# A change to a kernel

A Trainium2 kernel in raw Bass. Each change is traced through the code before it is run; then its result is given, and at the end why.

## The inputs

From the reference program:

~~~python
D_MODEL = 1024
BATCH = 1
SEQ = 1024
DEPTH = 1
DEC_BATCH = 8
DEC_SEQ = 1
PAST_LEN = 8192
PAGE_SIZE = 128
N_META = 16
MIX_WIDTH = D_MODEL
CONV_CH = MIX_WIDTH // 2
CONV_WIDTH = 3
RET_HEADS = 4
QK_DIM = (MIX_WIDTH // 2) // RET_HEADS
V_DIM = (MIX_WIDTH // 2) // RET_HEADS
RET_WIDTH = RET_HEADS * V_DIM
CHUNK = 128
D_FF = 4 * D_MODEL
ROPE_BASE = 10000.0
EPS = 1e-6
IN_WIDTHS = (CONV_CH, CONV_CH, CONV_CH, RET_HEADS * QK_DIM, RET_HEADS * QK_DIM, RET_WIDTH, RET_WIDTH)
IN_TOTAL = sum(IN_WIDTHS)
SPLITS = tuple(int(s) for s in np.cumsum(IN_WIDTHS)[:-1])
kernel_name = "hymba_conv_retention_decode_step"
_drawn_inputs = setup_inputs
def setup_inputs(seed: int = 0) -> dict:
    key = jax.random.key(seed)
    ks = jax.random.split(key, 16)
    f32 = jnp.float32
    return {
        "x_prompt": jax.random.normal(ks[0], (BATCH, SEQ, D_MODEL), f32),
        "x_sample": jax.random.normal(ks[1], (DEC_BATCH, DEC_SEQ, D_MODEL), f32),
        "cache_conv": jax.random.normal(ks[2], (DEPTH, DEC_BATCH, CONV_WIDTH - 1, CONV_CH), f32),
        "state_ret": 0.5 * jax.random.normal(ks[3], (DEPTH, DEC_BATCH, RET_HEADS, QK_DIM, V_DIM), f32),
        "meta_tokens": jax.random.normal(ks[4], (N_META, D_MODEL), f32),
        "norm_mix": 1.0 + 0.02 * jax.random.normal(ks[5], (DEPTH, D_MODEL), f32),
        "w_in": jax.random.normal(ks[6], (DEPTH, D_MODEL, IN_TOTAL), f32) * D_MODEL ** -0.5,
        "conv_w": jax.random.normal(ks[7], (DEPTH, CONV_WIDTH, CONV_CH), f32) * CONV_WIDTH ** -0.5,
        "w_out": jax.random.normal(ks[8], (DEPTH, MIX_WIDTH, D_MODEL), f32) * MIX_WIDTH ** -0.5,
        "norm_mlp": 1.0 + 0.02 * jax.random.normal(ks[9], (DEPTH, D_MODEL), f32),
        "w_up": jax.random.normal(ks[10], (DEPTH, D_MODEL, D_FF), f32) * D_MODEL ** -0.5,
        "w_down": jax.random.normal(ks[11], (DEPTH, D_FF, D_MODEL), f32) * D_FF ** -0.5,
        "norm_final": 1.0 + 0.02 * jax.random.normal(ks[12], (D_MODEL,), f32),
    }
def setup_inputs(seed=0):
    import zlib
    import numpy as np
    out = dict(_drawn_inputs(seed))
    spreads = {}
    factors = {'norm_mlp': 3.573, 'norm_final': 2.859}
    for name, (base, spread) in spreads.items():
        noise = np.random.default_rng([zlib.crc32(name.encode()), seed]).standard_normal(out[name].shape)
        drawn = base * np.exp(spread * noise) if base else spread * noise
        out[name] = __import__('jax').numpy.asarray(drawn.astype(out[name].dtype))
    for name, factor in factors.items():
        out[name] = (out[name] * factor).astype(out[name].dtype)
    return out
~~~

## The kernel

This version passes the check below. Parts that the changes do not touch are left out, as marked.

~~~python
from contextlib import ExitStack
import concourse.bass as bass
import numpy as np
from concourse import mybir
from concourse.alu_op_type import AluOpType as ALU
F32 = mybir.dt.float32
F32R = mybir.dt.float32r
ACT = mybir.ActivationFunctionType
P = 128
D = 1024
META = 16
SEQ = 1024
SAMPLES = 8
# ... lines 14 to 18 left out
KT = D // P
PROMPT = META + SEQ
COLS = PROMPT + SAMPLES
XT = -(-COLS // P)
LAST = COLS - (XT - 1) * P
TAIL = PROMPT - (XT - 1) * P
NT = 3
TW = (COLS - META) // NT
START = [META + TW * t for t in range(NT)]
INUNITS = 6
CH = D // 2
SCALE = float(DK) ** -0.5
U0, C0, B0, Q0, K0, V0, G0 = (4 * i for i in range(7))
# ... lines 32 to 41 stand in the diff
TQ = HALF // 2
SEQ_OUT = [(n, l) for n in range(KT) for l in ((0, 1) if n < 4 else (1, 0))]
GROUPS = len(SEQ_OUT)
A_OP = ((0, 0), 1, (0, 1), 2, 0, (1, 1), 3)
BANK = (0, 1, 0, 1, 2, 1, 2)
STARTS = (True, True, False, False, True, False, False)
UNITS = DFF // P // 2
# ... lines 49 to 59 left out
FIRST_AT = (2, 3, 4, 6)
def cols(half):
    c0 = META + HALF * half
    return c0, c0 + HALF
def mid_step(n):
    return {0: {4: 0}, 1: {1: 1, 4: 2}, 2: {1: 3, 4: 4}, 3: {1: 5, 4: 6}}[n]
def wide(t, first=0):
# ... lines 67 to 73 stand in the diff
AHEAD = {}
for _wi in range(5, 10):
    for _i in range(7):
        AHEAD.setdefault(min(28 + (28 * (_wi - 5) + 4 * _i) // 5 + 1, 55), []).append((_wi, _i))
FINAL = [(l, c, c + P) for l in range(2) for c in (0, P)] + [(0, 256, 384), (None, 496, HALF), (0, 384, 496), (1, 256, 384), (1, 384, 496)]
REST = 5
def chunk_step(half):
    return half - 15 if 15 <= half <= 15 + XT else None
def tok(i):
    return P * i, min(P * i + P, COLS)
def program(nc, io):
    ctx = ExitStack()
    with ctx:
        place = [16512]
        def at(name, shape, dt, offset):
            return nc.alloc_sbuf_tensor_at(name, [P, *shape], dt, offset=offset)
# ... lines 90 to 94 left out
        def sem(name):
            return ctx.enter_context(nc.semaphore(name))
        W4 = 4 * COLS
        a = region(2 * KT * W4)
        x_hi = at("x_hi", [KT, COLS], F32R, a)
        x_lo = at("x_lo", [KT, COLS], F32R, a + KT * W4)
        y = region(KT * W4)
        wv_hi = at("wv_hi", [KT, CH], F32R, y)
        wv_lo = at("wv_lo", [KT, CH], F32R, y + KT * CH * 4)
        y_raw = at("y_raw", [KT, COLS], F32, y)
        y_lo = at("y_lo", [KT, COLS], F32R, y)
        hid = at("hid", [KT, COLS], F32, a + KT * W4)
        o = region(XT * CH * 4 + 4 * W4)
# ... lines 108 to 113 stand in the diff
        y_hi = at("y_hi", [KT, 2, HALF], F32R, o)
        w = region(4 * 4096)
        w_raw = at("w_raw", [4, 1024], F32, w)
        w2 = region(4 * 4096)
        w_both = at("w_both", [2, 2, 1024], F32R, w2)
        w_hi, w_lo = w_both[:, :, 0, :], w_both[:, :, 1, :]
        rstd_at = region(W4)
        rstd_b = at("rstd_b", [COLS], F32, rstd_at)
        t = region(3 * W4 + XT * P * 4 + 2 * 4096)
        x_raw = at("x_raw", [3, D], F32, t)
        cu = at("cu", [COLS], F32, t)
        u_n = at("u_n", [COLS], F32, t + W4)
        o_tok = at("o_tok", [XT, P], F32, t + 2 * W4)
        q_dec = at("q_dec", [COLS], F32, t + 2 * W4 + XT * P * 4)
        state = at("state", [SAMPLES, P], F32, t + 3 * W4 + XT * P * 4)
        v_bc = at("v_bc", [SAMPLES, P], F32, t + 3 * W4 + XT * P * 4 + 4096)
# ... lines 130 to 136 stand in the diff
        s_msk = at("s_msk", [2, P], F32, w + 3 * 4096 + 1024)
        v_tail = at("v_tail", [P], F32, w + 3 * 4096 + 2048)
        o_smp = at("o_smp", [P], F32, w + 3 * 4096 + 2560)
        q_smp = at("q_smp", [SAMPLES, SAMPLES], F32, w + 3 * 4096 + 3072)
        S = at("S", [P], F32, region(512))
        mask = at("mask", [HEADS, P], F32, region(2048))
        dec = at("dec", [HEADS, P], F32, region(2048))
        hsc = at("hsc", [HEADS, 8], F32, region(128))
        ident_at = region(512)
        ident = at("ident", [P], F32, ident_at)
        ones = at("ones", [P], F32, region(512))
        prm = at("prm", [PROWS], F32, region(4 * PROWS))
        small = at("small", [104], F32, region(416))
        eps = small[:, 0:1]
        ssq_x, std_x, rstd_x = small[:, 1:10], small[:, 10:19], small[:, 19:28]
# ... lines 152 to 181 left out
        a1 = at("a1", [4, HALF], F32, o2)
# ... lines 183 to 202 left out
        def hid_half(n, l):
            return hid[:, n, META + HALF * l:META + HALF * l + HALF]
        def gain_at(n):
            return prm[:, GMLP + n:GMLP + n + 1]
        def acc(n, which):
            row, half = ACC[n][which]
# ... lines 209 to 214 stand in the diff
        bank = [pair[i // 2][:, i % 2, :] for i in range(8)]
        MAIN = bank[0:3]
        O_B, SC_B, KT_B, S_B, SMP_B = bank[3:8]
        XT_B = [(bank[3], bank[4]), (bank[5], bank[6])]
        x_in = [sem(f"x_in{i}") for i in range(3)]
        raw_in = [sem(f"raw_in{i}") for i in range(4)]
        ident_in, mix_in, prm_in, tab_in, rope_in = sem("ident_in"), sem("mix_in"), sem("prm_in"), sem("tab_in"), sem("rope_in")
        vs_out, state_in, vbc_in, gain_in = sem("vs_out"), sem("state_in"), sem("vbc_in"), sem("gain_in")
        state_out, S_out, conv_out = sem("state_out"), sem("S_out"), sem("conv_out")
# ... lines 224 to 233 stand in the diff
        score_done, masked, ktok_ready = sem("score_done"), sem("masked"), sem("ktok_ready")
        o_done, o_read, Sinc_done, S_ready = sem("o_done"), sem("o_read"), sem("Sinc_done"), sem("S_ready")
        std_ready, o_normed, yT_done, y_ready = sem("std_ready"), sem("o_normed"), sem("yT_done"), sem("y_ready")
        ksmp_ready, state_dec, state_new = sem("ksmp_ready"), sem("state_dec"), sem("state_new")
        smp_done, smp_read, qsmp_set, qsmp_ready = sem("smp_done"), sem("smp_read"), sem("qsmp_set"), sem("qsmp_ready")
        silu_done, vtail_ready = sem("silu_done"), sem("vtail_ready")
        yhi_done, ylo_done = sem("yhi_done"), sem("ylo_done")
        ctail_done, ctailT_done, crows_ready = sem("ctail_done"), sem("ctailT_done"), sem("crows_ready")
        xs_done, h_done, hsq_done, ssq_done = sem("xs_done"), sem("h_done"), sem("hsq_done"), sem("ssq_done")
        sum_done, std2_done, r_moved, rstd2_done, r_in = sem("sum_done"), sem("std2_done"), sem("r_moved"), sem("rstd2_done"), sem("r_in")
        one_done, t1_done, t2_done, t3_done, t4_done = sem("one_done"), sem("t1_done"), sem("t2_done"), sem("t3_done"), sem("t4_done")
        op_high, op_low = [sem(f"op_high{i}") for i in range(7)], [sem(f"op_low{i}") for i in range(7)]
        h_saved = [sem(f"h_saved{n}") for n in range(KT)]
        up_in, up_sums, up_high, up_ready = [sem("up_in0"), sem("up_in1")], sem("up_sums"), sem("up_high"), sem("up_ready")
        up_done, s1_done, x_copied, up_read = sem("up_done"), sem("s1_done"), sem("x_copied"), sem("up_read")
        up_scaled, mid_set, mid_sums = sem("up_scaled"), sem("mid_set"), sem("mid_sums")
        first_saved, rest_saved = [sem(f"first_saved{i}") for i in range(2)], [sem(f"rest_saved{i}") for i in range(2)]
        c22_saved, c21_saved = [sem(f"c22_saved{i}") for i in range(2)], [sem(f"c21_saved{i}") for i in range(2)]
        dn_in, dn_sums, dn_high, dn_ready = [sem("dn_in0"), sem("dn_in1")], sem("dn_sums"), sem("dn_high"), sem("dn_ready")
        dn_done, dn_read = sem("dn_done"), sem("dn_read")
        mid_in, mid_high, mid_ready = [sem(f"mid_in{j}") for j in range(7)], sem("mid_high"), sem("mid_ready")
        h_back, closed, gathered = [sem(f"h_back{i}") for i in range(4)], sem("closed"), sem("gathered")
        fT_done, fsq_done, fstd_done, frstd_done, f_ready = (sem(n) for n in (
            "fT_done", "fsq_done", "fstd_done", "frstd_done", "f_ready"))
        dve_own, passed = sem("dve_own"), sem("passed")
        def stores(passes, parity):
            return 16 * ((passes + 1 - parity) // 2)
        def wait_alone(engine, semaphore, value):
            engine.wait_ge(semaphore, value)
            engine.sem_inc(passed, 1)
# ... lines 264 to 281 left out
        def unit(slot, ktiles):
            return w_raw[:, slot, :].rearrange("p (k n) -> p k n", k=ktiles)
        block = ctx.enter_context(nc.Block())
        @block.sync
        def _(sp):
            def load_x(i):
                if i >= 3:
                    sp.wait_ge(xlo_done, 2 * (i - 2))
                    sp.wait_ge(ssqx_done, i - 2)
                s = i % 3
                if i == 0:
                    sp.dma_start(x_raw[META:P, s, :], xp[0:P - META, :]).then_inc(x_in[s], 16)
                elif i == XT - 1:
                    sp.dma_start(x_raw[0:TAIL, s, :], xp[SEQ - TAIL:SEQ, :]).then_inc(x_in[s], 16)
                    sp.dma_start(x_raw[TAIL:LAST, s, :], xs.rearrange("b s d -> (b s) d")).then_inc(x_in[s], 16)
                else:
                    sp.dma_start(x_raw[:, s, :], xp[P * i - META:P * i - META + P, :]).then_inc(x_in[s], 16)
            load_x(0)
            sp.dma_start(ident[:, :], io["ident"]).then_inc(ident_in, 16)
# ... lines 301 to 436 left out
            sp.dma_start(gain_f[:, :], io["norm_final"].unsqueeze(0).to_broadcast([P, D])).then_inc(gain_in, 16)
# ... lines 438 to 454 left out
        def _(pool):
            g = nc.gpsimd
            def gain(slot, loaded, gtile, ktiles=KT, k0=0):
                pool.wait_ge(raw_in[slot], loaded)
                wt = unit(slot, ktiles)
                gb = prm[:, gtile + k0:gtile + k0 + ktiles].unsqueeze(2).to_broadcast([P, ktiles, 1024 // ktiles])
                g.tensor_tensor(wt, wt, gb, ALU.mult).then_inc(w_gained, 1)
            pool.wait_ge(prm_ready, 1)
# ... lines 463 to 472 stand in the diff
                    if n + 2 < INUNITS:
                        gain((n + 2) % 3, raw_loaded_in(h, n + 2), GMIX)
                    elif not last:
                        gain((n + 2) % 3, raw_loaded_in(h + 1, n + 2 - INUNITS), GMIX)
# ... lines 477 to 483 stand in the diff
                    if n == 1:
                        pool.wait_ge(rot_added, 6 * h + 6)
                        pool.wait_ge(tab_in, 48)
                        full = (XT - 1) * P
                        g.tensor_tensor(q_dec[:, 0:full].rearrange("p (c i) -> p c i", i=P),
                                        q_rot[:, 0:full].rearrange("p (c i) -> p c i", i=P),
                                        dec[:, bass.ds(h, 1), :].to_broadcast([P, XT - 1, P]), ALU.mult)
                        g.tensor_tensor(q_dec[:, full:full + TAIL].unsqueeze(1), q_rot[:, full:full + TAIL].unsqueeze(1),
                                        dec[:, bass.ds(h, 1), 0:TAIL], ALU.mult).then_inc(q_ready, 1)
                    if n == 2:
                        for t in range(NT):
                            pool.wait_ge(main_read, G_HEAD * h + (G_IN + NT * n + t + 1))
                            a0, a1 = unit_cols(n, t)
                            g.tensor_tensor(u_n[:, a0:a1], u_n[:, a0:a1], rstd_b[:, a0:a1], ALU.mult).then_inc(u_ready, 1)
                    if n == 4:
                        pool.wait_ge(conv_done, h + 1)
                        yc = y_raw[:, bass.ds(h, 1), META:COLS]
                        g.tensor_tensor(yc, yc, rstd_b[:, META:COLS].unsqueeze(1), ALU.mult).then_inc(gate_ready, 1)
# ... lines 502 to 504 left out
            def residual(n):
                g.tensor_tensor(hid[:, n, META:COLS], x_hi[:, n, META:COLS], x_lo[:, n, META:COLS], ALU.add).then_inc(xs_done, 1)
            def up_sum(u, i):
# ... lines 508 to 520 left out
                if i == 0:
                    g.tensor_tensor(sums[0][:, :], a21, a22, ALU.add).then_inc(up_sums, 1)
                elif i == 1:
                    pool.wait_ge(up_sums, 4 * u + 1)
                    g.tensor_tensor(sums[1][:, :], sums[0][:, :], a11, ALU.subtract).then_inc(up_sums, 1)
                elif i == 2:
                    g.tensor_tensor(sums[2][:, :], a21, a11, ALU.subtract).then_inc(up_sums, 1)
                else:
                    pool.wait_ge(up_sums, 4 * u + 2)
                    g.tensor_tensor(sums[3][:, :], a12, sums[1][:, :], ALU.subtract).then_inc(up_sums, 1)
            pool.wait_ge(main_done, G_OUT)
# ... lines 532 to 534 left out
            pool.wait_ge(w_ready, U_OUT + KT)
# ... lines 536 to 538 left out
            pool.wait_ge(main_done, G_OUT + GROUPS)
# ... lines 540 to 543 left out
            def down_sum(wi):
# ... lines 545 to 552 left out
                g.tensor_tensor(dn_s[0][:, :, :], a21, a22, ALU.add).then_inc(dn_sums, 1)
                pool.wait_ge(dn_sums, 4 * wi + 1)
                g.tensor_tensor(dn_s[1][:, :, :], dn_s[0][:, :, :], a11, ALU.subtract).then_inc(dn_sums, 1)
                g.tensor_tensor(dn_s[2][:, :, :], a11, a21, ALU.subtract).then_inc(dn_sums, 1)
                pool.wait_ge(dn_sums, 4 * wi + 2)
                g.tensor_tensor(dn_s[3][:, :, :], a12, dn_s[1][:, :, :], ALU.subtract).then_inc(dn_sums, 1)
            def down_low(wi, i):
                n = dn_slot(wi)
                src = dn_raw[wi % 2][:, 2 * A_OP[i][0] + A_OP[i][1], :, :] if i in (0, 2, 5) else dn_s[A_OP[i]][:, :, :]
                pool.wait_ge(dn_high, 7 * wi + i + 1)
                g.tensor_tensor(dn_lo[n][i][:, :, :], src, dn_hi[n][i][:, :, :], ALU.subtract).then_inc(dn_ready, 1)
# ... lines 564 to 567 left out
            def close(q):
                b, n, ts = DN[q]
                c0, c1 = TQ * ts[0], TQ * (ts[-1] + 1)
                for which, seen in ((2, 1), (1, 2), (3, 5)):
                    pool.wait_ge(dn_read, 7 * q + (seen if q >= NW else 7))
                    c = acc(n, which)[:, c0:c1]
                    g.tensor_tensor(c, c, a1[:, n, c0:c1], ALU.add).then_inc(closed, 1)
# ... lines 575 to 588 left out
        def _(act):
            s = nc.scalar
            def high(slot, dst_slot, used, dst=w_hi):
                if used is not None:
                    act.wait_ge(main_done, used)
                s.activation(dst[:, dst_slot, :], w_raw[:, slot, :], ACT.Copy).then_inc(w_high, 1)
            act.dma_start(x_raw[0:META, 0, :], meta).then_inc(x_in[0], 16)
            act.dma_start(prm_raw[GMIX:GMIX + KT, :], io["norm_mix"].rearrange("l (k p) -> (l k) p", p=P)).then_inc(mix_in, 16)
            act.dma_start(prm_raw[GMLP:GMLP + KT, :], io["norm_mlp"].rearrange("l (k p) -> (l k) p", p=P)).then_inc(prm_in, 16)
            act.dma_start(prm_raw[CW:CW + 12, :], io["conv_w"].rearrange("l r (c p) -> (l r c) p", p=P)).then_inc(prm_in, 16)
# ... lines 599 to 610 stand in the diff
                if i > 1:
                    x_high(i)
                if i == 0:
                    act.wait_ge(prm_t, 1)
                    s.activation(prm[:, 0:KT], SMP_B[:, 0:KT], ACT.Copy).then_inc(prm_ready, 1)
                    x_high(0)
# ... lines 617 to 623 stand in the diff
                act.wait_ge(x_in[i % 3], 16 * (i // 3 + 1) + 16 * (i % 3 == 0) + 16 * (i == XT - 1))
                s.activation(q_dec[0:rows, 0:D], x_raw[0:rows, i % 3, :], ACT.Square, accum_out=ssq_x[0:rows, i:i + 1]).then_inc(ssqx_done, 1)
                act.wait_ge(ssqx_done, i + 1)
# ... lines 627 to 635 stand in the diff
                    c = step - 1
                    rows = P if c < XT - 1 else TAIL
                    act.wait_ge(o_done, 9 * h + c + 1)
                    s.activation(o_tok[0:rows, c, :], O_B[0:rows, 0:P], ACT.Copy)
                    s.activation(O_B[0:rows, P:2 * P], O_B[0:rows, 0:P], ACT.Square, accum_out=ms_o[0:rows, c:c + 1]).then_inc(o_read, 1)
                    act.wait_ge(o_read, 9 * h + c + 1)
                if step < XT:
                    c = step
                    rows = P if c < XT - 1 else TAIL
                    kd = KDEC if c < XT - 1 else KDECT
                    wait_alone(act, score_done, 9 * h + c + 1)
                    s.activation(k_tok[0:rows, c % 2, :], KT_B[0:rows, 0:P], ACT.Copy,
                                 scale=hsc[0:rows, bass.ds(h, 1), kd:kd + 1].rearrange("p a b -> p (a b)")).then_inc(ktok_ready, 1)
            def y_high(parts, l):
                c0, c1 = cols(l)
                for k0, k1 in parts:
                    ins = s.activation(y_hi[:, k0:k1, l, :], y_raw[:, k0:k1, c0:c1], ACT.Copy)
                ins.then_inc(yhi_done, 1)
            def head(h, last):
                for n in range(INUNITS):
# ... lines 656 to 659 left out
                    high((n + 1) % 3 if n + 1 < INUNITS else 0, (n + 1) % 2, G_HEAD * h + (G_IN + NT * n))
                    for t in range(NT):
# ... lines 662 to 664 left out
                        if j == 4:
                            act.wait_ge(rot_added, 6 * h + 3)
                            s.activation(k_smp, k_rot[:, PROMPT:COLS], ACT.Copy, scale=SCALE).then_inc(ksmp_ready, 1)
                            s.activation(v_tail[0:TAIL, :].unsqueeze(1), v[0:TAIL, XT - 1:XT, bass.ds(h * P, P)], ACT.Copy).then_inc(vtail_ready, 1)
                        if j == 5:
                            wait_alone(act, state_in, 16 * h + 16)
                            s.activation(state[:, :, :], state[:, :, :], ACT.Copy,
                                         scale=hsc[:, bass.ds(h, 1), GAM:GAM + 1].rearrange("p a b -> p (a b)")).then_inc(state_dec, 1)
                        if j == 6:
                            act.wait_ge(rot_added, 6 * h + 6)
                            act.wait_ge(qsmp_set, 1)
                            s.activation(q_smp[:, :, :].rearrange("p a b -> p (a b)")[:, 0:SAMPLES * SAMPLES:SAMPLES + 1],
                                         q_rot[:, PROMPT:COLS], ACT.Copy).then_inc(qsmp_ready, 1)
# ... lines 678 to 682 left out
                        if j == 12:
                            act.wait_ge(smp_done, h + 1)
                            s.activation(o_smp[0:SAMPLES, :], SMP_B[0:SAMPLES, 0:P], ACT.Copy)
                            s.activation(SMP_B[0:SAMPLES, P:2 * P], SMP_B[0:SAMPLES, 0:P], ACT.Square, accum_out=ms_o[0:SAMPLES, XT:XT + 1]).then_inc(smp_read, 1)
                            act.wait_ge(smp_read, h + 1)
                            s.activation(std_o[:, 0:XT - 1], ms_o[:, 0:XT - 1], ACT.Sqrt, scale=1.0 / DK, bias=eps)
                            s.activation(std_o[0:TAIL, XT - 1:XT], ms_o[0:TAIL, XT - 1:XT], ACT.Sqrt, scale=1.0 / DK, bias=eps[0:TAIL, :])
                            s.activation(std_o[0:SAMPLES, XT:XT + 1], ms_o[0:SAMPLES, XT:XT + 1], ACT.Sqrt, scale=1.0 / DK, bias=eps[0:SAMPLES, :]).then_inc(std_ready, 1)
                            act.wait_ge(S_ready, 9 * h + 9)
                            act.dma_start(io["new_ret_prompt"][0, 0, bass.ds(h, 1), :, :].rearrange("h d e -> (h d) e"), S[:, :]).then_inc(S_out, 16)
                        if n == 4:
                            a0, a1 = narrow(t)
                            wait_alone(act, main_read, G_HEAD * h + (G_IN + j + 1))
                            yg = y_raw[:, bass.ds(4 + h, 1), a0:a1]
                            s.activation(yg, yg, ACT.Silu).then_inc(silu_done, 1)
                if last:
# ... lines 699 to 701 left out
                    act.wait_ge(main_read, G_HEAD * h + (G_IN + NT * 5 + 2))
# ... lines 703 to 726 left out
            def op_split(i, k):
# ... lines 728 to 734 left out
                src = hid_half(n, 1 if i in (1, 4, 6) else 0)
# ... lines 736 to 781 left out
            def down_split(wi, i):
# ... lines 783 to 793 left out
                if i in (0, 2, 5):
                    act.wait_ge(dn_in[wi % 2], 64 * (wi // 2 + 1))
                    src = dn_raw[wi % 2][:, 2 * A_OP[i][0] + A_OP[i][1], :, :]
                else:
                    act.wait_ge(dn_sums, 4 * wi + A_OP[i] + 1)
                    src = dn_s[A_OP[i]][:, :, :]
# ... lines 800 to 811 left out
            for q in range(UNITS):
                for i in range(7):
                    if i == 0:
# ... lines 815 to 821 left out
                        s.activation(hid_half(0, 1).rearrange("p (t c) -> p t c", c=TQ), pair[0][:, :, 0:TQ], ACT.Copy).then_inc(s1_done, 1)
# ... lines 823 to 827 left out
                    if q == 0 and i == 2:
                        act.wait_ge(up_done, 3)
                        act.wait_ge(op_low[3], 1)
                        s.activation(hid_half(0, 0).rearrange("p (t c) -> p t c", c=TQ), pair[0][:, :, 0:TQ], ACT.Copy).then_inc(x_copied, 1)
# ... lines 832 to 865 left out
            for i in range(len(FINAL)):
                rows = final_rows(i)
                act.wait_ge(fT_done, i + 1)
                s.activation(sq_f[0:rows, :, :], final_bank(i)[0:rows, :, :], ACT.Square, accum_out=ssq_f[0:rows, i % 2:i % 2 + 1]).then_inc(fsq_done, 1)
# ... lines 870 to 872 left out
                s.activation(std_f[0:rows, i % 2:i % 2 + 1], ssq_f[0:rows, i % 2:i % 2 + 1], ACT.Sqrt, scale=1.0 / D, bias=eps[0:rows, :]).then_inc(fstd_done, 1)
        @block.vector
        def _(dve):
            d = nc.vector
            def low(slot, dst_slot, high_count, lo=w_lo, hi=w_hi):
                dve.wait_ge(w_high, high_count)
                d.tensor_tensor(lo[:, dst_slot, :], w_raw[:, slot, :], hi[:, dst_slot, :], ALU.subtract).then_inc(w_ready, 1)
# ... lines 880 to 932 stand in the diff
                if step:
                    c = step - 1
                    gp = GAMP if c < XT - 1 else GAMT
                    dve.wait_ge(Sinc_done, 9 * h + c + 1)
                    if c == 0:
                        dve.wait_ge(S_out, 16 * h + 16)
                        d.tensor_copy(S[:, :], S_B[:, 0:P]).then_inc(S_ready, 1)
                    else:
                        dve.wait_ge(S_ready, 9 * h + c)
                        d.scalar_tensor_tensor(out=S[:, :], in0=S[:, :], scalar=hsc[:, bass.ds(h, 1), gp:gp + 1].rearrange("p a b -> p (a b)"),
                                               in1=S_B[:, 0:P], op0=ALU.mult, op1=ALU.add).then_inc(S_ready, 1)
                if step < XT:
                    c = step
                    rows = P if c < XT - 1 else TAIL
                    dve.wait_ge(score_done, 9 * h + c + 1)
                    d.tensor_tensor(s_msk[0:rows, c % 2, 0:rows].unsqueeze(1), SC_B[0:rows, 0:rows].unsqueeze(1), mask[0:rows, bass.ds(h, 1), 0:rows], ALU.mult).then_inc(masked, 1)
            def y_low(parts, l, count):
                c0, c1 = cols(l)
                dve.wait_ge(yhi_done, count)
                for k0, k1 in parts:
                    ins = d.tensor_tensor(y_lo[:, k0:k1, c0:c1], y_raw[:, k0:k1, c0:c1], y_hi[:, k0:k1, l, :], ALU.subtract)
                ins.then_inc(ylo_done, 1)
            def head(h, last):
                own = [0]
                def mine(ins):
                    own[0] += 1
                    ins.then_inc(dve_own, 1)
                    dve.wait_ge(dve_own, OWN * h + own[0])
                most, rest = ((0, HEADS - 1), (HEADS, KT)), ((HEADS - 1, HEADS),)
                for n in range(INUNITS):
                    for t in range(NT):
                        j = NT * n + t
                        if t == 1:
                            low((n + 1) % 3 if n + 1 < INUNITS else 0, (n + 1) % 2, INUNITS * h + (U_IN + n + 2))
                        pb = MAIN[t]
                        a0, a1 = unit_cols(n, t)
                        w = a1 - a0
                        if chunk_step(2 * j) is not None:
                            retention(h, chunk_step(2 * j))
                        if j == 13:
# ... lines 973 to 976 left out
                            d.tensor_tensor(o_tok[:, 0:XT - 1, :], o_tok[:, 0:XT - 1, :], rstd_o[:, 0:XT - 1].unsqueeze(2).to_broadcast([P, XT - 1, P]), ALU.mult)
                            d.tensor_scalar(o_tok[0:TAIL, XT - 1, :], o_tok[0:TAIL, XT - 1, :], rstd_o[0:TAIL, XT - 1:XT], None, ALU.mult)
                            d.tensor_scalar(o_smp[0:SAMPLES, :], o_smp[0:SAMPLES, :], rstd_o[0:SAMPLES, XT:XT + 1], None, ALU.mult).then_inc(o_normed, 1)
                        if j == 15:
                            full = (XT - 1) * P
                            dve.wait_ge(silu_done, 3 * h + 3)
                            for i, (c0, c1, yb, p0) in enumerate(((META, 512, SC_B, META), (512, full, KT_B, 0), (full, COLS, S_B, 0))):
                                dve.wait_ge(yT_done, 3 * h + i + 1)
                                yr = y_raw[:, bass.ds(4 + h, 1), c0:c1]
                                d.tensor_tensor(yr, yb[:, p0:p0 + c1 - c0].unsqueeze(1), yr, ALU.mult).then_inc(y_ready, 1)
# ... lines 987 to 989 left out
                        dve.wait_ge(main_done, G_HEAD * h + (G_IN + j + 1))
                        if n < 2:
# ... lines 992 to 994 left out
                            d.tensor_tensor(rot1[:, sl, 0:w], pb[:, 0:w], cosr[:, a0:a1], ALU.mult)
                            d.tensor_tensor(rot2[0:64, sl, 0:w], pb[64:128, 0:w], sinr[64:128, a0:a1], ALU.mult)
                            d.tensor_tensor(rot2[64:128, sl, 0:w], pb[0:64, 0:w], sinr[0:64, a0:a1], ALU.mult).then_inc(main_read, 1)
                        elif n == 2:
                            d.tensor_tensor(u_n[:, a0:a1], pb[:, 0:w], rstd_b[:, a0:a1], ALU.mult).then_inc(main_read, 1)
# ... lines 1000 to 1081 left out
            def op_rest(i, k):
                n = k + 4 if i in (2, 6) else k
                dve.wait_ge(op_high[i], k + 1)
                src = hid_half(n, 1 if i in (1, 4, 6) else 0)
# ... lines 1086 to 1095 left out
            def up_low(u, i):
                dve.wait_ge(up_high, 7 * u + i + 1)
                if i in (0, 2, 5):
                    r, c = A_OP[i]
                    src = up_raw[u % 2][:, r, 4 * c:4 * c + 4, :]
                else:
                    src = (up_s if u else up_s0)[A_OP[i]][:, :].rearrange("p (k n) -> p k n", n=P)
# ... lines 1103 to 1138 left out
            def scaled(q, which):
                x = (b11, b22, b21, b12)[which]
                src = pair[0][:, :, 0:TQ] if q and which == 0 else x
# ... lines 1142 to 1228 left out
            def final_norm(i):
                rows = final_rows(i)
# ... lines 1231 to 1240 left out
            for q, (b, n, ts) in enumerate(DN):
                c0, c1 = TQ * ts[0], TQ * (ts[-1] + 1)
                for i in range(7):
                    src = half_bank(i)[:, 0:TQ].unsqueeze(1) if len(ts) == 1 else pair[BANK[i]][:, :, 0:TQ]
# ... lines 1245 to 1255 left out
                    if i == 0:
                        to = split(a1[:, n, c0:c1])
                    else:
                        to = split(acc(n, OF_STEP[i])[:, c0:c1])
                    if i == 0 and b == 0:
                        d.tensor_copy(to, src).then_inc(dn_read, 1)
                    elif b == 0 and i in (1, 2, 3, 5):
                        k = (1, 2, 3, 5).index(i)
                        dve.wait_ge(h_back[k], 16 * n + 16)
                        d.tensor_tensor(to, src, split(h_in[:, k, :]), ALU.add).then_inc(dn_read, 1)
                    else:
# ... lines 1267 to 1270 left out
                        d.tensor_tensor(to, src, to, ALU.add).then_inc(dn_read, 1)
# ... lines 1272 to 1287 left out
        def _(pe):
            m_ = nc.tensor
            def three(out, pairs, waits=None, middle=None):
                for i, (sh, sl, mh, ml) in enumerate(pairs):
                    if waits and i in waits:
                        pe.wait_ge(*waits[i])
                    m_.matmul(out, sh, mh, start=i == 0, stop=False)
                    m_.matmul(out, sh, ml, start=False, stop=False)
                    ins = m_.matmul(out, sl, mh, start=False, stop=i == len(pairs) - 1)
                    if middle and i == len(pairs) // 2 - 1:
                        middle()
                return ins
            def transposes(i):
                c0, c1 = tok(i)
                rows = c1 - c0
                pe.wait_ge(x_in[i % 3], 16 * (i // 3 + 1) + 16 * (i % 3 == 0) + 16 * (i == XT - 1))
                if i >= 2:
                    pe.wait_ge(xlo_done, 2 * i - 2)
                for k in range(KT):
                    ins = m_.transpose(XT_B[i % 2][k // 4][:, P * (k % 4):P * (k % 4) + rows], x_raw[0:rows, i % 3, P * k:P * k + P], ident[0:rows, 0:rows])
                    if k % 4 == 3:
# ... lines 1309 to 1338 stand in the diff
            pe.wait_ge(const_set, 2)
            keep_warm(WARM[0])
            pe.wait_ge(ident_in, 16)
            pe.wait_ge(mix_in, 16)
            m_.transpose(SMP_B[:, 0:KT], prm_raw[0:KT, :], ident[0:KT, 0:KT]).then_inc(prm_t, 1)
            transposes(0)
            keep_warm(WARM[1])
            for i in range(XT):
# ... lines 1347 to 1355 stand in the diff
            def retention(h, step):
                if step:
                    c = step - 1
                    c0 = P * c
                    tail = c == XT - 1
                    rows = TAIL if tail else P
# ... lines 1362 to 1365 left out
                    vc = v_tail[0:rows, :] if tail else v[:, c, bass.ds(h * P, P)]
                    if tail:
                        wait_alone(pe, vtail_ready, h + 1)
                    o1 = m_.matmul(O_B[0:rows, 0:P], s_msk[0:rows, c % 2, 0:rows], vc, start=True, stop=c == 0)
                    if c:
                        o1 = m_.matmul(O_B[0:rows, 0:P], q_dec[:, c0:c0 + rows], S[:, :], start=False, stop=True)
                    o1.then_inc(o_done, 1)
                    pe.wait_ge(ktok_ready, 9 * h + c + 1)
                    m_.matmul(S_B[:, 0:P], k_tok[0:rows, c % 2, :], vc, start=True, stop=True).then_inc(Sinc_done, 1)
                if step < XT:
                    c = step
                    c0 = P * c
                    rows = P if c < XT - 1 else TAIL
# ... lines 1379 to 1381 left out
                    m_.matmul(SC_B[0:rows, 0:rows], k_rot[:, c0:c0 + rows], q_dec[:, c0:c0 + rows], start=True, stop=True)
                    m_.transpose(KT_B[0:rows, 0:P], k_rot[:, c0:c0 + rows], ident[:, :]).then_inc(score_done, 1)
            def head(h, last):
                for n in range(INUNITS):
                    pe.wait_ge(w_ready, INUNITS * h + (U_IN + n + 1))
                    for t in range(NT):
                        j = NT * n + t
                        a0, a1 = unit_cols(n, t)
                        pe.wait_ge(main_read, G_HEAD * h + (G_IN + j - 2))
# ... lines 1391 to 1394 left out
                        three(MAIN[t][:, 0:a1 - a0], w_pairs(n % 2, x_hi, x_lo, a0, a1), middle=middle).then_inc(main_done, 1)
                        if chunk_step(2 * j + 1) is not None:
                            retention(h, chunk_step(2 * j + 1))
                        if j == 12:
                            pe.wait_ge(state_new, h + 1)
                            pe.wait_ge(qsmp_ready, h + 1)
                            for b in range(SAMPLES):
                                ins = m_.matmul(SMP_B[0:SAMPLES, 0:P], q_smp[:, b, :], state[:, b, :], start=b == 0, stop=b == SAMPLES - 1)
                            ins.then_inc(smp_done, 1)
                        if j == 14:
                            pe.wait_ge(o_normed, h + 1)
                            pe.wait_ge(S_ready, 9 * h + 9)
                            for c in range(XT):
                                rows = P if c < XT - 1 else TAIL
                                dst = (SC_B, KT_B, S_B)[c // 4][:, P * (c % 4):P * (c % 4) + rows]
                                ins = m_.transpose(dst, o_tok[0:rows, c, :], ident[0:rows, 0:rows])
                                if c == 3 or c == 7:
                                    ins.then_inc(yT_done, 1)
                            m_.transpose(S_B[:, TAIL:TAIL + SAMPLES], o_smp[0:SAMPLES, :], ident[0:SAMPLES, 0:SAMPLES]).then_inc(yT_done, 1)
# ... lines 1414 to 1418 left out
            for h in range(HEADS):
                ins = m_.transpose(SMP_B[0:2 + SAMPLES, P * h:P * h + P], c_tail[:, h, :], ident[:, :])
            ins.then_inc(ctailT_done, 1)
            def out_group(gi):
# ... lines 1423 to 1435 left out
                for t in range(2):
                    for idx, k in enumerate(K_ORDER):
# ... lines 1438 to 1444 left out
                        ins = m_.matmul(to, sl, mh, start=False, stop=idx == KT - 1)
                ins.then_inc(main_done, 1)
            def row_sums(t):
# ... lines 1448 to 1451 left out
                for l in range(2):
                    ins = m_.matmul(pair[3][:, l, 0:TQ], ones[:, :], ssq_h[:, l, TQ * t:TQ * t + TQ], start=True, stop=True)
# ... lines 1454 to 1456 left out
            def product(to, shs, sls, mhs, mls, i):
                last = len(mhs) - 1
                more = not STARTS[i]
                for k in range(len(mhs)):
                    m_.matmul(to, shs[k], mhs[k], start=STARTS[i] and k == 0, stop=False, skip_group_check=more)
                    m_.matmul(to, shs[k], mls[k], start=False, stop=False, skip_group_check=more)
                    ins = m_.matmul(to, sls[k], mhs[k], start=False, stop=k == last, skip_group_check=more)
                return ins
            for q in range(UNITS):
                for i in range(7):
# ... lines 1467 to 1488 left out
                    for t in range(2):
                        ins = product(pair[BANK[i]][:, t, 0:TQ], [up_hi[i][:, k, :] for k in range(4)], [up_lo[i][:, k, :] for k in range(4)],
# ... lines 1491 to 1494 left out
            def final_transposes(i):
# ... lines 1496 to 1505 left out
                for f in range(KT):
                    src = rest_f[:, f, :] if l is None else acc(f % 4, 2 * (f // 4) + l)[:, c0:c1]
                    ins = m_.transpose(final_bank(i)[0:final_rows(i), f // 4, P * (f % 4):P * (f % 4) + P], src, ident[:, :])
                ins.then_inc(fT_done, 1)
            for q, (b, n, ts) in enumerate(DN):
                wi = q if q < NW else q - 3
                for i in range(7):
# ... lines 1513 to 1529 left out
                    for t in ts:
                        ins = product(half_bank(i)[:, 0:TQ] if len(ts) == 1 else pair[BANK[i]][:, t, 0:TQ], [dn_hi[wn][i][:, k, :] for k in range(2)], [dn_lo[wn][i][:, k, :] for k in range(2)],
# ... lines 1532 to 1591 left out
~~~

## The check

Each version is built for the chip and then run in the instruction-level simulator with its race detector on. The run must end, and the outputs must be finite and agree with the reference within bounds. A version can fail by a data race, a semaphore race, a deadlock, NaN or inf, wrong values, a read of memory that it has not written, or a refusal by the build. The simulator fills memory that was never written with NaN and refuses most reads of bytes that still belong to an earlier tile.

## Change 1, to the kernel above

~~~diff
--- before.py
+++ after.py
@@ -32,10 +32,10 @@
 GMIX, GMLP, CW, CACHE = 0, KT, 2 * KT, 2 * KT + 12
 PROWS = CACHE + SAMPLES * 2 * 4
 GAM, GAMP, GAMT, KDEC, KDECT = range(5)
-G_IN = 2 * XT
+G_IN = XT
 G_HEAD = INUNITS * NT
 G_OUT = G_IN + HEADS * G_HEAD
-U_IN = 4
+U_IN = KT
 U_OUT = U_IN + HEADS * INUNITS
 LOADS_OUT = [1 + 2 * HEADS] * 3 + [1]
 HALF = (COLS - META) // 2
@@ -67,7 +67,7 @@
     return (first, START[0] + TW) if t == 0 else (START[t], START[t] + TW)
 CONV0 = META - 2
 def unit_cols(n, t):
-    return wide(t) if n < 2 else wide(t, CONV0) if n < 4 else narrow(t)
+    return wide(t) if n < 1 else narrow(t) if n < 2 else wide(t, CONV0) if n < 4 else narrow(t)
 def narrow(t):
     return START[t], START[t] + TW
 WARM = (8, 7)
@@ -108,6 +108,10 @@
         v = at("v", [XT, CH], F32, o)
         k_rot = at("k_rot", [COLS], F32, o + XT * CH * 4)
         q_rot = at("q_rot", [COLS], F32, o + XT * CH * 4 + W4)
+        x_end = at("x_end", [KT, 56], F32R, o + XT * CH * 4)
+        x_end0 = at("x_end0", [KT, 56], F32, o + XT * CH * 4)
+        vt = at("vt", [CH], F32, o + XT * CH * 4 + W4)
+        r_rows = at("r_rows", [P], F32, o + XT * CH * 4 + W4 + CH * 4)
         cosr = at("cosr", [COLS], F32, o + XT * CH * 4 + 2 * W4)
         sinr = at("sinr", [COLS], F32, o + XT * CH * 4 + 3 * W4)
         OP = 4 * 4 * HALF
@@ -130,7 +134,6 @@
         r1, r2 = region(8 * (START[0] + TW)), region(8 * (START[0] + TW))
         rot1 = at("rot1", [2, START[0] + TW], F32, r1)
         rot2 = at("rot2", [2, START[0] + TW], F32, r2)
-        diag = at("diag", [2, P], F32, r1)
         prm_raw = at("prm_raw", [P], F32, r2)
         c_rows = at("c_rows", [CH], F32, r1)
         k_tok = at("k_tok", [2, P], F32, w + 3 * 4096)
@@ -209,6 +212,7 @@
             return hid[:, row, META + HALF * half:META + HALF * half + HALF]
         h_dram = nc.dram_tensor("h_dram", (P, KT, COLS - META), F32, kind="Internal").ap()
         s_dram = nc.dram_tensor("s_dram", (COLS - META,), F32, kind="Internal").ap()
+        rx_dram = nc.dram_tensor("rx_dram", (XT * P,), F32, kind="Internal").ap()
         r_dram = nc.dram_tensor("r_dram", (COLS - META,), F32, kind="Internal").ap()
         m_dram = nc.dram_tensor("m_dram", (UNITS, P, 7, HALF), F32, kind="Internal").ap()
         pair = [ctx.enter_context(nc.psum_tensor(f"pair{i}", [P, 2, 512], F32)) for i in range(4)]
@@ -224,10 +228,10 @@
         y_stored = [sem(f"y_stored{i}") for i in range(4)]
         const_set, prm_t, prm_ready = sem("const_set"), sem("prm_t"), sem("prm_ready")
         xT_done, xhi_done, xlo_done = sem("xT_done"), sem("xhi_done"), sem("xlo_done")
-        ssqx_done, stdx_done, rstdx_done, diag_done = sem("ssqx_done"), sem("stdx_done"), sem("rstdx_done"), sem("diag_done")
+        ssqx_done, stdx_done, rstdx_done = sem("ssqx_done"), sem("stdx_done"), sem("rstdx_done")
+        rx_moved, pack_ready = sem("rx_moved"), sem("pack_ready")
         rope_ready = sem("rope_ready")
         w_gained, w_high, w_ready = sem("w_gained"), sem("w_high"), sem("w_ready")
-        wv_high, wv_ready = sem("wv_high"), sem("wv_ready")
         main_done, main_read = sem("main_done"), sem("main_read")
         rot_added, q_ready, u_ready, gate_ready = sem("rot_added"), sem("q_ready"), sem("u_ready"), sem("gate_ready")
         conv_done = sem("conv_done")
@@ -463,10 +467,12 @@
             for n in range(2):
                 gain(n, raw_loaded_in(0, n), GMIX)
             pool.wait_ge(rope_in, 32)
-            pool.wait_ge(main_read, G_IN)
+            pool.wait_ge(rx_moved, 32)
             g.tensor_tensor(cosr[:, :], cosr[:, :], rstd_b[:, :], ALU.mult)
             g.tensor_tensor(sinr[:, :], sinr[:, :], rstd_b[:, :], ALU.mult).then_inc(rope_ready, 1)
             pool.wait_ge(w_ready, U_IN)
+            pool.wait_ge(main_read, G_IN)
+            g.memset(q_rot[:, 0:META], 0.0)
             g.memset(q_smp[:, :, :], 0.0).then_inc(qsmp_set, 1)
             def head(h, last):
                 for n in range(INUNITS):
@@ -477,7 +483,7 @@
                     if n < 2:
                         for t in range(NT):
                             pool.wait_ge(main_read, G_HEAD * h + (G_IN + NT * n + t + 1))
-                            a0, a1 = wide(t)
+                            a0, a1 = unit_cols(n, t)
                             s = (NT * n + t) % 2
                             dst = (k_rot, q_rot)[n]
                             g.tensor_tensor(dst[:, a0:a1], rot1[:, s, 0:a1 - a0], rot2[:, s, 0:a1 - a0], ALU.add).then_inc(rot_added, 1)
@@ -599,12 +605,15 @@
             act.dma_start(prm_raw[CACHE:PROWS, :], io["cache_conv"].rearrange("l b r (c p) -> (l b r c) p", p=P)).then_inc(prm_in, 16)
             act.sem_inc(state_out, 16)
             act.sem_inc(S_out, 16)
-            act.sem_inc(w_high, U_IN)
             def x_high(i):
                 c0, c1 = tok(i)
                 for hf in range(2):
                     act.wait_ge(xT_done, 2 * i + hf + 1)
                     src = XT_B[i % 2][hf][:, :].rearrange("p (k c) -> p k c", c=P)[:, :, 0:c1 - c0]
+                    if i == XT - 1:
+                        if hf == 0:
+                            act.wait_ge(const_set, 3)
+                        s.activation(x_end[:, 4 * hf:4 * hf + 4, 0:LAST], src, ACT.Copy)
                     s.activation(x_hi[:, 4 * hf:4 * hf + 4, c0:c1], src, ACT.Copy).then_inc(xhi_done, 1)
             for i in range(XT):
                 rows = tok(i)[1] - tok(i)[0]
@@ -617,7 +626,7 @@
                     act.wait_ge(prm_ready, 1)
                     for k in range(KT):
                         act.wait_ge(raw_in[k // 2], 16)
-                        s.activation(wv_hi[:, k, :], unit(k // 2, 2)[:, k % 2, :], ACT.Copy, scale=prm[:, GMIX + k:GMIX + k + 1]).then_inc(wv_high, 1)
+                        s.activation(wv_hi[:, k, :], unit(k // 2, 2)[:, k % 2, :], ACT.Copy, scale=prm[:, GMIX + k:GMIX + k + 1]).then_inc(w_high, 1)
                     act.wait_ge(prm_t, 2)
                     s.activation(prm[:, KT:PROWS], SMP_B[:, KT:PROWS], ACT.Copy).then_inc(prm_ready, 1)
                     x_high(1)
@@ -627,9 +636,16 @@
                 if i == 0:
                     act.wait_ge(const_set, 2)
                 s.activation(std_x[0:rows, i:i + 1], ssq_x[0:rows, i:i + 1], ACT.Sqrt, scale=1.0 / D, bias=eps[0:rows, :]).then_inc(stdx_done, 1)
+            act.wait_ge(rstdx_done, XT)
+            act.wait_ge(prm_t, 3)
+            s.activation(r_rows[0:XT, :], SMP_B[0:XT, 0:P], ACT.Copy).then_inc(prm_ready, 1)
+            act.wait_ge(prm_ready, 3)
+            act.dma_start(rx_dram.rearrange("(c p) -> c p", p=P), r_rows[0:XT, :]).then_inc(rx_moved, 16)
             act.wait_ge(w_gained, 1)
             high(0, 0, None)
-            act.wait_ge(main_read, G_IN - 2)
+            act.wait_ge(rx_moved, 16)
+            act.dma_start(rstd_b[:, :], rx_dram[0:COLS].unsqueeze(0).to_broadcast([P, COLS])).then_inc(rx_moved, 16)
+            act.wait_ge(main_read, G_IN)
             act.dma_start(io["v_smp"], v[TAIL:LAST, XT - 1, :]).then_inc(vs_out, 16)
             def retention(h, step):
                 if step:
@@ -880,53 +896,50 @@
             dve.sem_inc(y_ready, 3)
             d.memset(eps, EPS).then_inc(const_set, 1)
             d.memset(ones[:, :], 1.0).then_inc(const_set, 1)
+            d.memset(rstd_x[:, XT - 1:XT], 0.0)
+            d.memset(x_end0[:, :, :], 0.0).then_inc(const_set, 1)
             def read_v(i):
                 rows = tok(i)[1] - tok(i)[0]
-                gi = max(2 * i - 1, 0)
-                dve.wait_ge(main_done, gi + 1)
-                d.tensor_scalar(v[0:rows, i, :], MAIN[gi % 3][0:rows, :], rstd_x[0:rows, i:i + 1], None, ALU.mult).then_inc(main_read, 1)
-            def read_r(i):
-                c0, c1 = tok(i)
-                gi = 2 * i + 2 if i < XT - 1 else 2 * i + 1
-                dve.wait_ge(main_done, gi + 1)
-                d.tensor_copy(rstd_b[:, c0:c1], MAIN[gi % 3][:, 0:c1 - c0]).then_inc(main_read, 1)
+                dve.wait_ge(rstdx_done, i + 1)
+                dve.wait_ge(main_done, i + 1)
+                src = MAIN[i % 3][0:rows, :]
+                if i == XT - 1:
+                    d.tensor_copy(vt[0:rows, :], MAIN[i % 3][32:32 + rows, :]).then_inc(pack_ready, 1)
+                    dve.wait_ge(pack_ready, 3)
+                    d.tensor_tensor(vt[0:rows, :], src, vt[0:rows, :], ALU.add).then_inc(pack_ready, 1)
+                    dve.wait_ge(pack_ready, 4)
+                    src = vt[0:rows, :]
+                d.tensor_scalar(v[0:rows, i, :], src, rstd_x[0:rows, i:i + 1], None, ALU.mult).then_inc(main_read, 1)
             def row_rms(i):
                 rows = tok(i)[1] - tok(i)[0]
                 dve.wait_ge(stdx_done, i + 1)
                 d.reciprocal(rstd_x[0:rows, i:i + 1], std_x[0:rows, i:i + 1]).then_inc(rstdx_done, 1)
-                dve.wait_ge(rstdx_done, i + 1)
-                d.tensor_scalar(diag[0:rows, i % 2, 0:rows], ident[0:rows, 0:rows], rstd_x[0:rows, i:i + 1], None, ALU.mult).then_inc(diag_done, 1)
             dve.wait_ge(ident_in, 16)
             def x_low(i):
                 c0, c1 = tok(i)
                 for hf in range(2):
                     dve.wait_ge(xhi_done, 2 * i + hf + 1)
                     src = XT_B[i % 2][hf][:, :].rearrange("p (k c) -> p k c", c=P)[:, :, 0:c1 - c0]
+                    if i == XT - 1:
+                        d.tensor_tensor(x_end[:, 4 * hf:4 * hf + 4, 32:32 + LAST], src, x_hi[:, 4 * hf:4 * hf + 4, c0:c1], ALU.subtract).then_inc(pack_ready, 1)
                     d.tensor_tensor(x_lo[:, 4 * hf:4 * hf + 4, c0:c1], src, x_hi[:, 4 * hf:4 * hf + 4, c0:c1], ALU.subtract).then_inc(xlo_done, 1)
             for i in range(XT):
                 if i != 1:
                     x_low(i)
                 if i == 0:
                     for k in range(KT):
-                        dve.wait_ge(wv_high, k + 1)
+                        dve.wait_ge(w_high, k + 1)
                         d.scalar_tensor_tensor(out=wv_lo[:, k, :], in0=unit(k // 2, 2)[:, k % 2, :], scalar=prm[:, GMIX + k:GMIX + k + 1],
-                                               in1=wv_hi[:, k, :], op0=ALU.mult, op1=ALU.subtract).then_inc(wv_ready, 1)
-                    dve.wait_ge(wv_ready, KT)
-                    dve.sem_inc(w_ready, U_IN)
+                                               in1=wv_hi[:, k, :], op0=ALU.mult, op1=ALU.subtract).then_inc(w_ready, 1)
                     x_low(1)
                 if i >= 2:
                     read_v(i - 2)
-                if i >= 3:
-                    read_r(i - 3)
                 if i >= 1:
                     row_rms(i - 1)
+            row_rms(XT - 1)
             read_v(XT - 2)
-            read_r(XT - 3)
-            row_rms(XT - 1)
             low(0, 0, U_IN + 1)
             read_v(XT - 1)
-            read_r(XT - 2)
-            read_r(XT - 1)
             dve.wait_ge(rope_ready, 1)
             OWN = 3
             def retention(h, step):
@@ -1309,30 +1322,30 @@
                         ins.then_inc(xT_done, 1)
             def v_rows(i):
                 c0, c1 = tok(i)
-                gi = max(2 * i - 1, 0)
                 pe.wait_ge(xlo_done, 2 * i + 2)
-                if gi >= 3:
-                    pe.wait_ge(main_read, gi - 2)
-                out = MAIN[gi % 3][0:c1 - c0, :]
+                if i >= 3:
+                    pe.wait_ge(main_read, i - 2)
+                if i == XT - 1:
+                    pe.wait_ge(pack_ready, 2)
+                    for k in range(KT):
+                        m_.matmul(MAIN[i % 3][0:56, :], x_end[:, k, :], wv_hi[:, k, :], start=k == 0, stop=False, skip_group_check=True)
+                    for k in range(KT):
+                        ins = m_.matmul(MAIN[i % 3][0:LAST, :], x_end[:, k, 0:LAST], wv_lo[:, k, :], start=False, stop=k == KT - 1, skip_group_check=True)
+                    ins.then_inc(main_done, 1)
+                    return
+                out = MAIN[i % 3][0:c1 - c0, :]
                 for k in range(KT):
                     if i == 0:
                         if k == KT - 2:
                             pe.wait_ge(prm_in, 48)
                             m_.transpose(SMP_B[:, 0:PROWS], prm_raw[0:PROWS, :], ident[0:PROWS, 0:PROWS]).then_inc(prm_t, 1)
                             transposes(1)
-                        pe.wait_ge(wv_ready, k + 1)
+                        pe.wait_ge(w_ready, k + 1)
                     m_.matmul(out, x_hi[:, k, c0:c1], wv_hi[:, k, :], start=k == 0, stop=False)
                     m_.matmul(out, x_lo[:, k, c0:c1], wv_hi[:, k, :], start=False, stop=False)
                     if k < KT - 1:
                         m_.matmul(out, x_hi[:, k, c0:c1], wv_lo[:, k, :], start=False, stop=False)
                 m_.matmul(out, x_hi[:, KT - 1, c0:c1], wv_lo[:, KT - 1, :], start=False, stop=True).then_inc(main_done, 1)
-            def rms_columns(i):
-                c0, c1 = tok(i)
-                rows = c1 - c0
-                gi = 2 * i + 2 if i < XT - 1 else 2 * i + 1
-                pe.wait_ge(diag_done, i + 1)
-                pe.wait_ge(main_read, gi - 2)
-                m_.matmul(MAIN[gi % 3][:, 0:rows], ones[0:rows, :], diag[0:rows, i % 2, 0:rows], start=True, stop=True).then_inc(main_done, 1)
             def keep_warm(n):
                 for _ in range(n):
                     m_.matmul(MAIN[2][:, 0:P], ones[:, :], ones[:, :], start=True, stop=True)
@@ -1347,9 +1360,9 @@
                 v_rows(i)
                 if i + 2 < XT:
                     transposes(i + 2)
-                if i >= 1:
-                    rms_columns(i - 1)
-            rms_columns(XT - 1)
+                if i == XT - 2:
+                    pe.wait_ge(rstdx_done, XT)
+                    m_.transpose(SMP_B[0:XT, 0:P], rstd_x, ident[:, :]).then_inc(prm_t, 1)
             def w_pairs(slot, src_hi, src_lo, a0, a1, order=range(KT), width=P, n0=0, hi=w_hi, lo=w_lo):
                 return [(hi[:, slot, width * k + n0:width * k + n0 + P], lo[:, slot, width * k + n0:width * k + n0 + P],
                          src_hi[:, k, a0:a1], src_lo[:, k, a0:a1]) for k in order]
~~~

### Trace

1. The hunks in order.
 - Constants: `G_IN` goes 18 → 9 and `U_IN` 4 → 8. `unit_cols` gives unit 1 (q) `narrow`.
 - New SBUF names: `x_end`/`x_end0` on `k_rot`'s bytes, `vt` and `r_rows` on `q_rot`'s. `diag` goes. DRAM gains `rx_dram`.
 - Semaphores: `diag_done`, `wv_high`, `wv_ready` go; `rx_moved`, `pack_ready` come.
 - Pool: waits `rx_moved` 32, later `main_read` 9, zeroes `q_rot[:, 0:META]`, uses `unit_cols`.
 - ACT: copies the last x tile to `x_end` too, counts wv on `w_high`, sends the transposed rstd through DRAM into `rstd_b`.
 - DVE: new memsets, `read_v` on bank i%3, a packed last tile, no `read_r`.
 - PE: `v_rows(8)` packed, `rms_columns` gone, one transpose of `rstd_x` into `SMP_B`.

2. Numbers. COLS=1048, XT=9, LAST=24, TAIL=16, TW=344, START=[16,360,704], W4=4192, PROWS=92. `x_end` takes 8·56·4=1792 bytes of 4192. `vt` takes 2048 and `r_rows` 512, so 2560 of 4192. All fit inside their aliased rows; no region grows.

3. Does the MAIN rotation survive `G_IN`=9? `v_rows(i)` writes MAIN[i%3] and waits `main_read` ≥ i-2: i=3 waits 1 (bank 0, `read_v(0)`), i=7 waits 5 (bank 1, `read_v(4)`), i=8 waits 6 (bank 2, `read_v(5)`). Head unit j=0 waits 9-2=7, which is `read_v(6)` on bank 0; j=1 waits 8, j=2 waits 9. Since 9 is a multiple of 3, t matches. Every earlier reader of the bank is counted.

4. `w_high`/`w_ready` counts. ACT increments `w_high` for k=0..7, reaching 8; DVE waits k+1. `high(0,0,None)` makes 9 and `low(0, 0, U_IN + 1)` waits 9. `w_ready` rises 1..8 with the wv_lo writes, which PE follows with `w_ready, k + 1`; `low` makes 9, and the head waits U_IN+0+1=9. The old bulk `sem_inc` calls on both sides are gone, so nothing counts twice. Pool's `q_smp` memset lands in raw slot 3; `w_ready` ≥ 8 says k=6 and 7 were read. The SP reload waits are left out, so they are not judged.

5. Packed last tile, writes. DVE zeroes `x_end0` and raises `const_set` to 3; ACT waits 3 at hf=0 before writing columns 0:24. DVE writes 32:56 after `xhi_done` 17 and 18, each raised after that ACT wait, so the memset is complete. `pack_ready` becomes 1, 2. PE waits 2, which covers both ACT halves through `xhi_done`. Columns 24:32 hold zeros, so there is no NaN.

6. Packed matmuls. The first has `start=k == 0` and writes MAIN[2][0:56], quadrants 0 and 1. It clears and sets the bits there. The others add. The second loop adds x_hi·wv_lo to 0:24 with start False, on set bits. Rows 0:24 get hi·hi+hi·lo, rows 32:56 get lo·hi: the same three products as before. Is reading rows 32:56 without their own `stop` a fault? The Trainium skill's PSUM page gives `last_mm` no observable effect and permits a synchronised mid-group read; `main_done` follows the last matmul in order. The matmuls carry `skip_group_check=True`. It holds.

7. Packed read. `tensor_copy(vt[0:rows], MAIN[2][32:56])` starts on a quadrant and spans 24 partitions; the head's rotation already shifts partitions with `pb[64:128]`. It raises `pack_ready` to 3, DVE waits 3, the add raises 4, DVE waits 4, then scales. The add has one PSUM input. Values are right, and each own-engine dependency has a wait.

8. `read_v` against `rstd_x`: `read_v(0)` runs at loop i=2 after `row_rms(0)` at i=1. `read_v(6)` is in loop 8, `row_rms(7)` and `row_rms(8)` precede `read_v(7)` and `read_v(8)`. `rstdx_done` i+1 always comes from earlier DVE code.

9. The rstd path. PE waits `rstdx_done` 9 after `v_rows(7)` and transposes `rstd_x` [128,9] into SMP_B[0:9, 0:128]. Columns 0..7 have 128 rows (tile 0 includes meta rows), and column 8 has rows 24:128 from the memset, which precedes row_rms(8) through the following `const_set` memset. Did ACT finish reading the parameters in SMP_B? Its copy `prm[:, KT:PROWS]` precedes every later `stdx_done`, which `rstdx_done` 9 depends on. So this bank write is ordered.

10. ACT waits `prm_t` 3, copies to `r_rows`, waits its own `prm_ready` 3, issues the store, waits `rx_moved` 16, then issues the broadcast load to 32. Only one DMA is in flight on the semaphore, so 16 and 32 are unambiguous. Row c, column p is token 128c+p, and 1152 elements match `XT * P`. Pool waits 32 before scaling cosr; DVE waits `rope_ready` before its first use of `rstd_b` in n=2.

11. Is there a cycle? PE's wait for `rstdx_done` 9 needs `x_low(8)`, `read_v(6)` (main_done 7, already issued) and `row_rms(8)`, hence ACT's step 8, which needs transposes(8), issued at i=6 behind `xlo_done` 14. `v_rows(8)` needs `pack_ready` 2 and `main_read` 6, both before DVE's `low`. `low` needs ACT `high`, after `prm_t` 3, before `v_rows(8)`. Pool's gain 0 precedes its `rx_moved` wait. ACT's `main_read` 9 follows all it must supply. No cycle in the printed lines.

12. Aliased bytes. Could Pool's zeroing of q_rot bytes 0:64 hit `vt`? It waits `main_read` 9, raised by the final read of `vt`. `r_rows` (q_rot columns 512:640) was drained before `rx_moved` 32. `k_rot` over `x_end` is written after `main_read` ≥ 10, following `main_done` 9. The sample `v` DMA waits 9 also, and `read_v(8)` is the ninth.

13. Narrow q. Head unit 1 at t=0 covers 16:360 in DVE and Pool alike. q_rot 0:16 stays zero for all heads because no head writes it. q_dec 0:16 is zero, so meta rows of `o_tok` are 0, their square sum 0, and Sqrt with bias eps gives a finite reciprocal. The y multiply starts at META and S depends on k and v only, with k still wide. No output takes meta q. The memset's completion is covered by the `qsmp_set` memset behind it and `rot_added` increments on Pool; partitions stay with the same core.

14. Removed waits: `diag_done` guarded only `diag`; old `main_read` waits for `read_r` went with those groups. `v_smp` moved from 16 to all 9 groups. `SMP_B`'s next writer at j=12 waits `qsmp_ready`, raised by ACT after its read.

15. Forecast: nothing printed breaks. The riskiest new access is the read of MAIN[2][32:56] and its packed operand, closed by `pe.wait_ge(pack_ready, 2)` and `dve.wait_ge(main_done, i + 1)`. What remains is the left-out SP waits under new `U_IN` and a builder check on the F32 alias that zeroes an F32R operand. A pass is expected.

Verdict before the run: it passes the check (chance of passing: 83 in 100).

### Result

The version read memory that it had not written, or went out of bounds.

~~~text
RuntimeError: Attempt to read data for sbuf tensor x_end_59 (id: 16) accessed memory that's potentially conflicting with
  - x_end0_60 (line 89, 
~~~

## Trying a fix

The message, cut after `(line 89, `, reports a read of `x_end` that meets bytes held by `x_end0`. The change places both names on `k_rot`'s bytes. DVE zeroes all 56 columns under `x_end0`. ACT then rewrites columns 0:24 under `x_end`, and DVE rewrites 32:56. Columns 24:32 of each of the eight k rows stay `x_end0`'s. The first packed matmul for the last tile reads `x_end[:, k, :]`, all 56 columns, so its read crosses that gap. The line that sets it off is `d.memset(x_end0[:, :, :], 0.0)`; the zeros are right but bear the wrong name. The gap must be written under `x_end`, before `xhi_done` 17 and 18. ACT has a finite source there and already writes F32R. `vt` and `r_rows` are read only under the names that wrote them.

~~~diff
--- before.py
+++ after.py
@@ -110,5 +110,4 @@
         q_rot = at("q_rot", [COLS], F32, o + XT * CH * 4 + W4)
         x_end = at("x_end", [KT, 56], F32R, o + XT * CH * 4)
-        x_end0 = at("x_end0", [KT, 56], F32, o + XT * CH * 4)
         vt = at("vt", [CH], F32, o + XT * CH * 4 + W4)
         r_rows = at("r_rows", [P], F32, o + XT * CH * 4 + W4 + CH * 4)
@@ -615,4 +614,5 @@
                             act.wait_ge(const_set, 3)
                         s.activation(x_end[:, 4 * hf:4 * hf + 4, 0:LAST], src, ACT.Copy)
+                        s.activation(x_end[:, 4 * hf:4 * hf + 4, LAST:32], src[:, :, 0:32 - LAST], ACT.Copy, scale=0.0)
                     s.activation(x_hi[:, 4 * hf:4 * hf + 4, c0:c1], src, ACT.Copy).then_inc(xhi_done, 1)
             for i in range(XT):
@@ -897,6 +897,5 @@
             d.memset(eps, EPS).then_inc(const_set, 1)
             d.memset(ones[:, :], 1.0).then_inc(const_set, 1)
-            d.memset(rstd_x[:, XT - 1:XT], 0.0)
-            d.memset(x_end0[:, :, :], 0.0).then_inc(const_set, 1)
+            d.memset(rstd_x[:, XT - 1:XT], 0.0).then_inc(const_set, 1)
             def read_v(i):
                 rows = tok(i)[1] - tok(i)[0]
~~~

All 56 columns now belong to `x_end`. The eight gap columns are finite x values times 0.0, and the following `xhi_done` increment covers them, as it covers columns 0:24. `const_set` still reaches 3, now on the `rstd_x` memset, so ACT's wait still orders that memset before `row_rms(8)`. No space is added. The remaining risk is a fault hidden behind this read: the packed PSUM group, the transpose of `rstd_x`, or left-out SP waits under the new counts. Chance of passing: 77 in 100.

The patched version passed the check.

The run confirms that the read is accepted once `x_end` owns the gap, and that the outputs agree; the patched version was not run on a chip. The patch writes the gap under the reader's name and gives up no part of the packing. The matmul reads zeros in the gap in both versions, each time ordered before the read, so the patch satisfies the check's ownership rule and corrects no value. "The gap must be written under `x_end`, before `xhi_done` 17 and 18" is too strict: a DVE write ordered before `pack_ready` 2 would also serve.

## Why change 1 failed

The deciding rule comes from the stated check: most reads through one tensor of bytes that still belong to another are refused, whatever value they hold. Before the change the last tile was read as `x_hi` and `x_lo`, each written under its own name. The objection is to ownership alone: the old zeros were the right value and were ordered before the PE. The failing version was not run on a chip.

The trace in hindsight. Step 5 stopped short at "Columns 24:32 hold zeros, so there is no NaN." The zeros are there, but that is not enough for the read to be accepted. It checked the value and the ordering of those bytes, but not the name under which they were written, though the declarations printed both tensors at one offset. Setting the columns written under `x_end` against the columns read would have shown the gap.

Step 12, on aliased bytes, took up `k_rot` over `x_end` and passed over `x_end0` under it. Step 15 was false in "nothing printed breaks". It came near the place with "a builder check on the F32 alias", but took it for a check at build time and left it open. The packed operand that it called riskiest was closed with `pe.wait_ge(pack_ready, 2)`, a line that orders the accesses and says nothing about ownership. Steps 6 and 7, on the packed products and their read, hold, and the patched version keeps their lines.

To carry over. When a change writes bytes through one tensor and reads them through another that overlaps it, list the bytes later written under the reader's own name and compare them with the bytes read. Under this check, any gap in the read still belongs to the tensor that wrote it last, whatever value it holds and however well it is ordered.
